# A change to a kernel

A Trainium2 kernel in raw Bass. Each change is traced through the code before it is run; then its result is given, and at the end why.

## The inputs

From the reference program:

~~~python
D_MODEL = 2048
BATCH = 1
SEQ = 256
DEPTH = 2
HEAD_DIM = 128
N_HEADS = D_MODEL // HEAD_DIM
N_HEADS_A = N_HEADS // 2
N_HEADS_B = N_HEADS - N_HEADS_A
N_HEADS_C = N_HEADS
DILATED_CONFIGS = ((128, 1), (512, 4), (2048, 16))
MOBA_BLOCK = 256
MOBA_TOPK = 3
MOBA_Q_CHUNK = 16
FOX_Q_BLOCK = 128
FORGET_BIAS_MEAN = 2.0
ROT_DIM = HEAD_DIM // 4
ROPE_THETA = 500000.0
MEM_TOKENS = 256
MEM_HEADS = 4
MEM_HEAD_DIM = 128
D_FF = ((8 * D_MODEL // 3 + 255) // 256) * 256
CONV_WIDTH = 3
RMS_EPS = 1e-6
N_EVEN = (DEPTH + 1) // 2
N_ODD = DEPTH // 2
kernel_name = "hybrid_dilated_moba_fox_trunk"
_drawn_inputs = setup_inputs
def setup_inputs(seed: int = 0) -> dict:
    key = jax.random.key(seed)
    ks = jax.random.split(key, 24)
    f32 = jnp.float32
    def nrm(k, shape, fan_in):
        return jax.random.normal(k, shape, f32) * (fan_in ** -0.5)
    def gain(k, shape):
        return 1.0 + 0.02 * jax.random.normal(k, shape, f32)
    w_ab = (N_HEADS_A + N_HEADS_B) * HEAD_DIM
    w_c = N_HEADS_C * HEAD_DIM
    w_m = MEM_HEADS * MEM_HEAD_DIM
    x = jax.random.normal(ks[0], (BATCH, SEQ, D_MODEL), f32)
    mem = jax.random.normal(ks[1], (BATCH, MEM_TOKENS, D_MODEL), f32)
    positions = (jax.random.randint(ks[2], (BATCH, 1), 0, 1024, dtype=jnp.int32)
                 + jnp.arange(SEQ, dtype=jnp.int32)[None, :])
    return {
        "x": x,
        "mem": mem,
        "positions": positions,
        "w_in_ab": nrm(ks[3], (N_EVEN, D_MODEL, 3 * w_ab), D_MODEL),
        "w_out_ab": nrm(ks[4], (N_EVEN, w_ab, D_MODEL), w_ab),
        "w_in_c": nrm(ks[5], (N_ODD, D_MODEL, 3 * w_c + N_HEADS_C), D_MODEL),
        "b_f": FORGET_BIAS_MEAN + 0.5 * jax.random.normal(ks[6], (N_ODD, N_HEADS_C), f32),
        "w_out_c": nrm(ks[7], (N_ODD, w_c, D_MODEL), w_c),
        "g_mix_pre": gain(ks[8], (DEPTH, D_MODEL)),
        "g_mix_post": gain(ks[9], (DEPTH, D_MODEL)),
        "g_mem_kv": gain(ks[10], (DEPTH, D_MODEL)),
        "g_mem_pre": gain(ks[11], (DEPTH, D_MODEL)),
        "g_mem_post": gain(ks[12], (DEPTH, D_MODEL)),
        "w_mq": nrm(ks[13], (DEPTH, D_MODEL, w_m), D_MODEL),
        "w_mk": nrm(ks[14], (DEPTH, D_MODEL, w_m), D_MODEL),
        "w_mv": nrm(ks[15], (DEPTH, D_MODEL, w_m), D_MODEL),
        "w_mo": nrm(ks[16], (DEPTH, w_m, D_MODEL), w_m),
        "g_ffn_pre": gain(ks[17], (DEPTH, D_MODEL)),
        "g_ffn_post": gain(ks[18], (DEPTH, D_MODEL)),
        "w_up": nrm(ks[19], (DEPTH, D_MODEL, 2 * D_FF), D_MODEL),
        "conv_w": nrm(ks[20], (DEPTH, CONV_WIDTH, 2 * D_FF), CONV_WIDTH),
        "conv_b": 0.02 * jax.random.normal(ks[21], (DEPTH, 2 * D_FF), f32),
        "w_down": nrm(ks[22], (DEPTH, D_FF, D_MODEL), D_FF),
    }
def setup_inputs(seed=0):
    import zlib
    import numpy as np
    out = dict(_drawn_inputs(seed))
    spreads = {}
    factors = {'g_mix_post': 2.809,
     'g_mem_pre': 3.643,
     'g_mem_post': 3.461,
     'g_ffn_pre': 3.033,
     'g_ffn_post': 4.301,
     'conv_b': 3.005}
    for name, (base, spread) in spreads.items():
        noise = np.random.default_rng([zlib.crc32(name.encode()), seed]).standard_normal(out[name].shape)
        drawn = base * np.exp(spread * noise) if base else spread * noise
        out[name] = __import__('jax').numpy.asarray(drawn.astype(out[name].dtype))
    for name, factor in factors.items():
        out[name] = (out[name] * factor).astype(out[name].dtype)
    return out
~~~

## The kernel

This version passes the check below. Parts that the changes do not touch are left out, as marked.

~~~python
from contextlib import ExitStack
import numpy as np
import concourse.bass as bass
from concourse import mybir
F32 = mybir.dt.float32
F32R = mybir.dt.float32r
I32 = mybir.dt.int32
ALU = mybir.AluOpType
ACT = mybir.ActivationFunctionType
AX = mybir.AxisListType
P = 128
D = 2048
SEQ = 256
HALF = 2
KT = D // P
# ... lines 16 to 21 left out
N = 512
SLAB_KT = 2
# ... lines 24 to 31 left out
D_GROUPS = D // N
FF_GROUPS = D_FF // N
FF_TILES = 2 * FF_KT
CW = 3
# ... lines 36 to 51 left out
def build(nc, x, mem, positions, w_in_ab, w_out_ab, w_in_c, b_f, w_out_c,
# ... lines 53 to 58 left out
    with ctx:
# ... lines 60 to 70 left out
        x_sb = place("x_sb", [P, HALF, D])
# ... lines 72 to 78 left out
        yg = place("yg", [P, HALF, D])
# ... lines 80 to 85 left out
        g_post = place("g_post", [P, 2, N])
# ... lines 87 to 90 left out
        KB = 1024
# ... lines 92 to 96 left out
        x_t = place("x_t", [P, KT, SEQ], at=big_at + 48 * KB)
# ... lines 98 to 132 left out
        minus_half = place("minus_half", [P, HALF])
        half_pi = place("half_pi", [P, 1])
        stats = place("stats", [P, 4, 32])
        acc = ctx.enter_context(nc.psum_tensor("acc", [P, 2, HALF, N], F32))
# ... lines 137 to 139 left out
        def sem(name):
            if name not in made:
                made[name] = ctx.enter_context(nc.semaphore(name))
            return made[name]
        raw_landed = [sem(f"raw_landed_{i}") for i in range(RING)]
        hi_ready = sem("hi_ready")
        lo_ready = sem("lo_ready")
        slab_used = sem("slab_used")
        x_turned_landed = [sem(f"x_turned_landed_{kt}") for kt in range(SLAB_KT)]
        x_turned_landed += [sem(f"x_turned_landed_slab_{s}") for s in range(1, KT // SLAB_KT)]
        zeros_set = sem("zeros_set")
        warmed = sem("warmed")
        m_turned_landed = [sem(f"m_turned_landed_{m}") for m in range(KT // SLAB_KT)]
        x_landed = [sem(f"x_landed_{c}") for c in range(D_GROUPS)]
        ident_landed = sem("ident_landed")
        gains_landed = sem("gains_landed")
        angles_landed = sem("angles_landed")
        first_w = [sem("first_w_landed"), sem("first_w_hi"), sem("first_w_lo")]
        first_a = [sem("first_a_hi"), sem("first_a_lo")]
        out_stored = sem("out_stored")
        PER_LAYER = dict(
            xT=11, a_hi=22, a_lo=22, x_sq=8, xc=4, rstd=1, y_half=4, y_sq=8, yc=6, y_rstd=2, yg_done=8,
            g_landed_0=32, g_landed_1=32, x_new=16,
# ... lines 163 to 169 left out
        def LS(layer, name):
            return sem(name)
        def LV(layer, name, value):
            return sem(name), value + layer * PER_LAYER.get(name, 0)
        def stat(row, a, b):
            return stats[:, row, a:b]
# ... lines 176 to 193 left out
        def y_count(sub, g, h):
            return y_order(sub).index((g, h)) + 1
        SUBS = []
        for L in range(LAYERS):
            SUBS += [("mix", L), ("mem", L), ("ffn", L)]
        PRE = {"mix": 0, "mem": 2, "ffn": 3}
        POST = {"mix": g_mix_post, "mem": g_mem_post, "ffn": g_ffn_post}
        def prev_sub(sub):
            i = SUBS.index(sub)
            return SUBS[i - 1] if i else None
        def S(sub, name):
            return sem(f"{sub[0]}_{name}")
        def SV(sub, name, value):
            before = 0 if sub[0] == "mix" and name in ("x_new", "xT", "a_hi", "a_lo") else PER_LAYER.get(name, 0)
            return sem(f"{sub[0]}_{name}"), value + sub[1] * before
        def gain(sub, kt):
            return gT[:, PRE[sub[0]], sub[1], kt:kt + 1]
        def pair_heads(q):
            return (2 * q, 2 * q + 1) if 0 <= q < HEADS // 2 else ()
        def u_banks(par):
            side = (tp, aux)[par]
            return (acc[:, par, 0, :], acc[:, par, 1, :], side[:, 0, :], side[:, 1, :])
        def u_half(par, k, b):
            at = slice(b * SEQ, (b + 1) * SEQ)
            return acc[:, par, :, at] if k == 0 else (tp, aux)[par][:, :, at]
# ... lines 219 to 224 left out
        def _(sp):
            def slab(n, s, src):
                if not (isinstance(n, int) and n < RING):
                    sp.wait_ge(lo_ready, n - (RING - 1))
                sp.dma_start(raw[:, s], src.rearrange("(j p) n -> p j n", p=P)).then_inc(raw_landed[s], 16)
            def groups(n0, w, cols, slabs):
                for g, c0 in enumerate(cols):
                    for s in range(slabs):
                        n = n0 + g * slabs + s
                        slab(n, n % RING, w[s * SLAB_KT * P:(s + 1) * SLAB_KT * P, c0:c0 + N])
            def groups_loop(n0, w, count, col0, stride, slabs, pair=1):
                with sp.Fori(0, count) as i:
                    for g in range(pair):
                        for s in range(slabs):
                            k = g * slabs + s
# ... lines 240 to 245 stand in the diff
                w_in, w_out = w_ins[L], w_outs[L]
                qkv = n0 + PHASE["qkv"]
                for s in range(GS):
                    if L == 0 and s == 0:
                        sp.dma_start(raw[:, 0, 1, :], w_in[P:2 * P, 0:N]).then_inc(raw_landed[0], 16)
                        continue
                    slab(qkv + s, (qkv + s) % RING, w_in[s * SLAB_KT * P:(s + 1) * SLAB_KT * P, 0:N])
                if L:
                    sp.wait_ge(slab_used, n0)
                small = LS(L, "tables_landed")
                def load_tables():
                    sp.dma_start(masks[:, 0, :], causal_mask).then_inc(small, 16)
                    sp.dma_start(masks[:, 1, :], dilated_mask).then_inc(small, 16)
                    sp.dma_start(convT[:].rearrange("p t c -> p (t c)"), conv[L]).then_inc(small, 16)
# ... lines 260 to 273 left out
                if L:
                    sp.wait_ge(*LV(L, "qk_t", 8))
                    sp.dma_start(wf_raw[:], w_in[:, 3 * D:3 * D + HEADS].rearrange("(t p) n -> p t n", p=P))\
                        .then_inc(small, 16)
                    sp.dma_start(bf_sb[:], b_f[0].rearrange("(h o) -> h o", o=1)).then_inc(small, 16)
                    groups(qkv + 4 * pair + GS, w_in, [9 * N, 10 * N, 11 * N], GS)
                groups(n0 + PHASE["mk"], w_mk[L], [0], GS)
                for g in range(D_GROUPS):
                    groups(n0 + PHASE["out"] + g * GS, w_out, [g * N], GS)
                groups(n0 + PHASE["mq"], w_mq[L], [0], GS)
                groups(n0 + PHASE["mv"], w_mv[L], [0], GS)
                for g in range(D_GROUPS):
                    groups(n0 + PHASE["mo"] + g * MEM_GS, w_mo[L], [g * N], MEM_GS)
                with sp.Fori(0, FF_GROUPS) as i:
                    for g in range(2):
                        for s in range(GS):
                            k = g * GS + s
                            slab(i * (2 * GS) + (n0 + PHASE["up"] + k), k % RING,
                                 w_up[L][s * SLAB_KT * P:(s + 1) * SLAB_KT * P, bass.ds(i * N + g * D_FF, N)])
# ... lines 293 to 300 stand in the diff
        @block.scalar
        def _(act):
            def split(n, s):
                act.wait_ge(raw_landed[s], landed(n, s))
                if not (isinstance(n, int) and n < RING):
                    act.wait_ge(slab_used, n - (RING - 1))
                act.activation(w_hi[:, s], raw[:, s], ACT.Copy).then_inc(hi_ready, 1)
            def landed(n, s):
                if isinstance(n, int):
                    return 16 * (n // RING + 1)
                return (n - s) * (16 // RING) + 16
# ... lines 312 to 315 left out
            def load_x_turned(s):
                act.dma_start(x_t[:, SLAB_KT * s:SLAB_KT * (s + 1), :], x_turned[s]).then_inc(x_turned_landed[s + 1], 16)
            def load_x(c):
                cols = slice(c * N, (c + 1) * N)
                act.dma_start(x_sb[:, :, cols], x[0, :, cols].rearrange("(h p) n -> p h n", p=P)).then_inc(x_landed[c], 16)
# ... lines 321 to 325 left out
            def first_hi(s):
                act.wait_ge(x_turned_landed[s + 1], 16)
                if s == GS - 1:
                    act.wait_ge(warmed, 1)
                for kt in range(SLAB_KT * s, SLAB_KT * (s + 1)):
                    act.activation(a_hi[:, kt, :], x_t[:, kt, :], ACT.Copy, scale=gain(SUBS[0], kt))\
                        .then_inc(first_a[0], 1)
            def norm_hi(sub, i):
                act.wait_ge(*SV(sub, "xT", i + 1))
                for j in range(SLAB_KT):
                    bank, kt, cols = item_tile(sub, i, j)
                    act.activation(a_hi[:, kt, cols], bank, ACT.Copy, scale=gain(sub, kt)).then_inc(S(sub, "a_hi"), 1)
            squared = {"last": None}
            def square(src, h, c, at, scratch, done):
# ... lines 340 to 342 left out
                act.activation(scratch[:], src, ACT.Square, scale=float(D) ** -0.5,
# ... lines 344 to 346 left out
            def x_squares(sub, c):
                if sub == SUBS[0]:
                    act.wait_ge(x_landed[c], 16)
                for h in range(HALF):
                    square(x_sb[:, h, c * N:(c + 1) * N], h, c, (0, 0), junk, S(sub, "x_sq"))
            def gain_chunk(sub, g):
                if g >= 2:
                    act.wait_ge(*SV(sub, "yg_done", y_count(sub, g - 2, 1)))
                elif prev_sub(sub):
                    act.wait_ge(*SV(prev_sub(sub), "yg_done", y_count(prev_sub(sub), 2 + g, 1)))
                row = POST[sub[0]][sub[1]:sub[1] + 1, g * N:(g + 1) * N]
                act.dma_start(g_post[:, g % 2, :], row.to_broadcast([P, N]))\
                    .then_inc(S(sub, f"g_landed_{g % 2}"), 16)
            def start(sub, n):
                if sub == SUBS[0]:
# ... lines 362 to 371 left out
                for s in range(2, GS):
                    if sub == SUBS[0] and s + 3 < GS:
                        load_x_turned(s + 3)
                    if sub == SUBS[0] and s == 4:
                        load_rope()
                    if sub == SUBS[0] and s >= 5:
                        load_x(s - 5)
                    split(n + s + 2, (n + s + 2) % RING)
                    if sub == SUBS[0]:
# ... lines 381 to 384 left out
                    if 2 <= s < 2 + D_GROUPS and sub != SUBS[0]:
                        x_squares(sub, s - 2)
                    if s in (GS - 2, GS - 1) and sub[0] != "ffn" and sub != SUBS[0]:
                        gain_chunk(sub, s - (GS - 2))
            def y_square(sub, g, h, n_done):
                if n_done is None:
                    act.wait_ge(*SV(sub, "y_half", TAIL if g == D_GROUPS - 1 else TAIL - MEM_GS))
                else:
                    act.wait_ge(slab_used, n_done)
                over = sub[0] == "ffn" and (g, h) != (D_GROUPS - 1, 1)
                square(acc[:, g % 2, h, :], h, g, (3, 0), junk_ffn if over else junk, S(sub, "y_sq"))
# ... lines 396 to 405 left out
                ahead(e - 2)
                if sub[0] == "mem":
                    y_square(sub, 2, 1, e - MEM_GS)
                if after:
                    norm_hi(after, 0)
                ahead(e - 1)
                if after:
                    norm_hi(after, 1)
                y_square(sub, 3, 1, e)
            for L in range(LAYERS):
                n0 = L * LAYER_SLABS
# ... lines 417 to 424 stand in the diff
                    act.wait_ge(first_w[0], 16)
                    act.activation(w_hi[:, 0, 0, :], raw[:, 0, 0, :], ACT.Copy).then_inc(first_w[1], 1)
                    act.wait_ge(gains_landed, 16)
                    act.wait_ge(x_turned_landed[0], 16)
                    act.activation(a_hi[:, 0, :], x_t[:, 0, :], ACT.Copy, scale=gain(SUBS[0], 0)).then_inc(first_a[0], 1)
                    act.wait_ge(raw_landed[0], 16)
                    act.activation(w_hi[:, 0, 1, :], raw[:, 0, 1, :], ACT.Copy).then_inc(hi_ready, 1)
                    act.wait_ge(x_turned_landed[1], 16)
                    act.activation(a_hi[:, 1, :], x_t[:, 1, :], ACT.Copy, scale=gain(SUBS[0], 1)).then_inc(first_a[0], 1)
                    load_x_turned(2)
                    split(1, 1)
# ... lines 436 to 438 left out
                def qk_evac(G, par):
                    act.wait_ge(slab_used, G * GS + (n0 + PHASE["qkv"] + GS))
                    act.wait_ge(*SV(mix, "rstd", 1))
                    if not (isinstance(G, int) and G < 2):
                        act.wait_ge(*LV(L, "qk_t", G - 1))
                    act.activation(qk_stage[:, par, 0, :], acc[:, par, 0, :], ACT.Copy,
                                   scale=stat(1, 0, 1)).then_inc(LS(L, "qk_ev_a"), 1)
                def qk_store(G):
                    act.wait_ge(*LV(L, "qk_t", G + 1))
                    act.activation(qkT[:, bass.ds(G * 4, 2), :],
                                   tp[:, 0, :].rearrange("p (a b) -> p a b", a=2), ACT.Copy)\
# ... lines 450 to 457 left out
                def first_group(n):
                    for s in range(GS):
# ... lines 460 to 463 left out
                        if s == 3:
                            act.wait_ge(sem("angles"), 1)
                            act.activation(sin_t[:], ang[:, 4], ACT.Sin).then_inc(sem("tables"), 1)
                            act.activation(cos_t[:], ang[:, 5], ACT.Sin, bias=half_pi[:], scale=-1.0)\
                                .then_inc(sem("tables"), 1)
# ... lines 469 to 481 left out
                def v_evac(vg):
                    act.wait_ge(slab_used, n0 + PHASE["qkv"] + (9 + vg) * GS)
                    act.activation(v_sb[:, 0, vg * N:(vg + 1) * N], acc[:, vg % 2, 0, :], ACT.Copy,
                                   scale=stat(1, 0, 1)).then_inc(LS(L, "v_ev_a"), 1)
                def load_mem(c):
                    act.dma_start(mem_in[:], mem[0, :, c * N:(c + 1) * N].rearrange("(h p) n -> p h n", p=P))\
                        .then_inc(sem("mem_landed"), 16)
# ... lines 489 to 491 left out
                def mem_step(q):
# ... lines 493 to 496 left out
                    if not 0 <= q < 4 * D_GROUPS:
                        return
                    c, r = q // 4, q % 4
                    if r in (1, 2):
                        m = 2 * c + r - 1
                        act.wait_ge(m_turned_landed[m], 16 * (L + 1))
                        for j in range(SLAB_KT):
                            kt = SLAB_KT * m + j
                            act.activation(m_hi[:, kt, :], m_t[:, kt, :], ACT.Copy,
                                           scale=gT[:, 1, L, kt:kt + 1]).then_inc(LS(L, "m_hi"), 1)
                    if r == 2 and L == 0:
                        act.wait_ge(sem("mem_landed"), 16 * (c + 1))
                        for h in range(HALF):
                            square(mem_in[:, h, :], h, c, (0, 8), junk, sem("mem_sq"))
                        if c + 1 < D_GROUPS:
                            act.wait_ge(sem("mem_sq"), HALF * (c + 1))
                            load_mem(c + 1)
                for vg in range(4):
                    for s in range(GS):
# ... lines 516 to 522 left out
                        if L and vg == 1 and s == 2:
                            act.wait_ge(*LV(L, "tables_landed", 16 * 5))
                            act.activation(wf_hi[:], wf_raw[:], ACT.Copy).then_inc(LS(L, "wf_hi"), 1)
                        if L and vg == 2 and s == 4:
                            act.wait_ge(*LV(L, "fg", 3))
                            act.activation(fabs[:], fabs[:], ACT.Exp, scale=-1.0).then_inc(LS(L, "fe"), 1)
# ... lines 529 to 532 left out
                def o_hi(h):
                    act.wait_ge(*LV(L, "o_t", h + 1))
                    act.activation(a_hi[:, h, :], acc[:, 1, h % 2, 0:SEQ], ACT.Copy).then_inc(LS(L, "o_hi"), 1)
# ... lines 536 to 542 left out
                def prob_store(h):
# ... lines 544 to 546 left out
                    act.activation(probT[:, h % 2, :], aux[:, h % 2, 0:W0 + W1], ACT.Copy).then_inc(LS(L, "p_st"), 1)
# ... lines 548 to 555 left out
                def m_evac(n_done, par, dst, scale, done):
                    act.wait_ge(slab_used, n_done)
                    act.activation(dst[:, 0, :], acc[:, par, 0, :], ACT.Copy, scale=scale).then_inc(done, 1)
                n = n0 + PHASE["mk"]
                for s in range(GS):
# ... lines 561 to 564 left out
                    if s == GS - 1:
                        act.wait_ge(sem("m_rstd"), 1)
                        m_evac(n + GS, 0, mk_stage, stat(1, 2, 3), LS(L, "m_ev_a"))
                    ahead(n + s)
                def y_group(sub, g, s, slabs, n):
# ... lines 570 to 572 left out
                    if 1 <= g < D_GROUPS - 1 and s == 1:
                        gain_chunk(sub, g + 1)
                def m_store(k, dst):
                    act.wait_ge(*LV(L, "mqk_t", k + 1))
                    act.activation(dst[:, 0:2, :], aux[:, 0, :].rearrange("p (a b) -> p a b", a=2), ACT.Copy)\
                        .then_inc(LS(L, "mqk_st_a"), 1)
                n = n0 + PHASE["out"]
                for g in range(D_GROUPS):
                    for s in range(GS):
                        y_group(mix, g, s, GS, n)
                        if g * GS + s >= D_GROUPS * GS - TAIL:
                            continue
# ... lines 585 to 594 left out
                def m_probs(h):
                    act.wait_ge(*LV(L, "m_max", h + 1))
                    for t in range(HALF):
                        act.activation(mprob[:, h, t * SEQ:(t + 1) * SEQ], tp[:, h % 2, t * SEQ:(t + 1) * SEQ],
                                       ACT.Exp, scale=SCALE, bias=stats[:, 2, 8 * h + 2 + t:8 * h + 3 + t],
                                       accum_out=stats[:, 2, 8 * h + 4 + t:8 * h + 5 + t])\
                            .then_inc(LS(L, "m_exp"), 1)
                def m_prob_store(h):
                    act.wait_ge(*LV(L, "mp_t", h + 1))
                    act.activation(mprobT[:, h, :], aux[:, h % 2, :], ACT.Copy).then_inc(LS(L, "mp_st"), 1)
                n = n0 + PHASE["mv"]
                for s in range(GS):
                    if s == 0:
                        act.wait_ge(*SV(mm, "rstd", 1))
                        m_evac(n, 0, mq_stage, stat(1, 0, 1), LS(L, "m_ev_a"))
# ... lines 610 to 617 left out
                act.activation(mv_sb[:, 0, :], acc[:, 1, 0, :], ACT.Copy, scale=stat(1, 2, 3)).then_inc(LS(L, "m_ev_a"), 1)
                for h in range(MEM_HEADS):
                    act.wait_ge(*LV(L, "mo_t", h + 1))
                    act.activation(a_hi[:, h, :], m_out(h), ACT.Copy).then_inc(LS(L, "mo_hi"), 1)
                n = n0 + PHASE["mo"]
                for g in range(2):
                    for s in range(MEM_GS):
                        y_group(mm, g, s, MEM_GS, n)
                        if g * MEM_GS + s < D_GROUPS * MEM_GS - TAIL:
# ... lines 627 to 630 left out
                def u_evac():
                    act.wait_ge(slab_used, n0 + PHASE["up"] + GS)
                    act.activation(u_stage[:, 0, :], acc[:, 0, 0, :], ACT.Copy, scale=stat(1, 0, 1))\
                        .then_inc(LS(L, "u_ev_a"), 1)
                def u_copy(G, dst, par):
                    act.wait_ge(slab_used, G * GS + (n0 + PHASE["up"] + GS))
                    if not (isinstance(G, int) and G < 2):
                        act.wait_ge(*LV(L, "conv_done", (G - 1) * 8))
                    for k in range(2):
                        act.activation(dst[:, 2 * k:2 * k + 2, :], u_half(par, k, 1), ACT.Copy)\
                            .then_inc(LS(L, "u_cp"), 1)
                def conv_tap(G, src, dst, par, i):
# ... lines 643 to 649 left out
                    for j in range(4):
                        c = i * 4 + (j + par * FF_KT)
                        act.activation(dst[:, j, :], src(j), ACT.Identity,
                                       scale=tap(CW - 1, c), bias=tap(CW, c)).then_inc(LS(L, "tap_a"), 1)
# ... lines 654 to 658 left out
                def hid_hi_part(i):
                    act.wait_ge(*LV(L, "prod", i + 1))
                    act.activation(hid_hi[:, bass.ds(i * 4, 4), :], conv_val[:], ACT.Copy).then_inc(LS(L, "hid_hi"), 1)
# ... lines 662 to 668 left out
                def up_pair(i, n, first):
                    for q in range(GS if first else 0, 2 * GS):
                        if not first:
                            val_tail(i - 1, q)
                        if q == GS:
                            if first:
                                act.wait_ge(*SV(ffn, "rstd", 1))
# ... lines 676 to 686 left out
                    up_pair(i, i * (2 * GS) + n, False)
                n = n0 + PHASE["down"]
                for g in range(D_GROUPS):
                    for s in range(FF_GS):
                        if g == 0:
                            val_tail(FF_GROUPS - 1, s)
                            if s in (8, 9):
                                act.wait_ge(*LV(L, "u_done", 2 * FF_GROUPS - 1))
                                gain_chunk(ffn, s - 8)
                        y_group(ffn, g, s, FF_GS, n)
# ... lines 697 to 702 stand in the diff
                dve.wait_ge(hi_ready, n + 1)
                dve.tensor_tensor(w_lo[:, s], raw[:, s], w_hi[:, s].bitcast(F32), ALU.subtract).then_inc(lo_ready, 1)
            def ahead(n, s=None):
                if isinstance(n, int) and n + AHEAD >= TOTAL_SLABS:
                    return
                split(n + AHEAD, (n + AHEAD) % RING if s is None else (s + AHEAD) % RING)
            def add_y(before, h, x0, width, done):
                dve.wait_ge(*SV(before, "y_rstd", h + 1))
                dve.wait_ge(*SV(before, "yg_done", y_count(before, 3, h)))
                xs = x_sb[:, h, x0:x0 + width]
                dve.scalar_tensor_tensor(out=xs, in0=yg[:, h, x0:x0 + width], scalar=stat(1, 4 + h, 5 + h),
                                         in1=xs, op0=ALU.mult, op1=ALU.add).then_inc(done, 1)
            def norm_add(sub, i):
                s, hs = item(sub, i)
                if prev_sub(sub):
                    for h in hs:
                        add_y(prev_sub(sub), h, s * SLAB_KT * P, SLAB_KT * P, S(sub, "x_new"))
            def first_lo(a, b):
                if b == KT:
                    dve.wait_ge(warmed, 1)
                for kt in range(a, b):
                    dve.wait_ge(first_a[0], kt + 1)
                    dve.scalar_tensor_tensor(out=a_lo[:, kt, :], in0=x_t[:, kt, :], scalar=gain(SUBS[0], kt),
                                             in1=a_hi[:, kt, :].bitcast(F32), op0=ALU.mult, op1=ALU.subtract)\
                        .then_inc(first_a[1], 1)
            def norm_lo(sub, i):
                dve.wait_ge(*SV(sub, "a_hi", SLAB_KT * (i + 1)))
                for j in range(SLAB_KT):
                    bank, kt, cols = item_tile(sub, i, j)
                    dve.scalar_tensor_tensor(out=a_lo[:, kt, cols], in0=bank, scalar=gain(sub, kt),
                                             in1=a_hi[:, kt, cols].bitcast(F32),
                                             op0=ALU.mult, op1=ALU.subtract).then_inc(S(sub, "a_lo"), 1)
            def y_gain(sub, g, h):
                dve.wait_ge(*SV(sub, f"g_landed_{g % 2}", 16 * (g // 2 + 1)))
                dve.wait_ge(*SV(sub, "y_sq", y_count(sub, g, h)))
                dve.tensor_tensor(yg[:, h, g * N:(g + 1) * N], acc[:, g % 2, h, :], g_post[:, g % 2, :], ALU.mult)\
                    .then_inc(S(sub, "yg_done"), 1)
            def angles():
# ... lines 741 to 747 left out
                chain = sem("angle_steps")
# ... lines 749 to 754 left out
                for h in range(HALF):
                    then(dve.tensor_scalar(ang[:, 0, h, :], invf[:], pos_f[:, h:h + 1], None, ALU.mult))
                then(dve.tensor_scalar(ang[:, 1], ang[:, 0], 1.0 / two_pi, None, ALU.mult))
                then(dve.tensor_scalar(ang[:, 2], ang[:, 1], magic, None, ALU.add))
                then(dve.tensor_scalar(ang[:, 1], ang[:, 2], -magic, None, ALU.add))
                for k, (c, a, b) in enumerate(((c1, 0, 2), (c2, 2, 3), (c3, 3, 2), (c4, 2, 3))):
                    then(dve.scalar_tensor_tensor(out=ang[:, b], in0=ang[:, 1], scalar=-c, in1=ang[:, a],
                                                  op0=ALU.mult, op1=ALU.add))
                edge = float(np.nextafter(np.float32(np.pi), np.float32(0)))
                then(dve.tensor_scalar(ang[:, 4], ang[:, 3], edge, -edge, ALU.min, ALU.max))
                then(dve.tensor_scalar(ang[:, 2], ang[:, 4], -1.0, None, ALU.mult))
                dve.tensor_tensor(ang[:, 5], ang[:, 2], ang[:, 4], ALU.max).then_inc(sem("angles"), 1)
            def start(sub, n):
                if sub == SUBS[0]:
# ... lines 769 to 785 left out
                for s in range(2, GS):
                    if sub != SUBS[0] and 2 * LEAD + s < ITEMS:
                        norm_add(sub, 2 * LEAD + s)
                    split(n + s + 2, (n + s + 2) % RING)
                    if sub == SUBS[0]:
# ... lines 791 to 794 left out
            def tail(sub, after, e):
                ahead(e - 4)
                if sub[0] == "mem":
                    for h in range(HALF):
                        y_gain(sub, 1, h)
                ahead(e - 3)
                if sub[0] == "mem":
                    y_gain(sub, 2, 0)
                y_gain(sub, 3, 0)
# ... lines 804 to 806 left out
                if sub[0] == "mem":
                    y_gain(sub, 2, 1)
# ... lines 809 to 811 left out
                y_gain(sub, 3, 1)
            dve.memset(a_lo[:, KT - 1, :].bitcast(F32), 0.0).then_inc(zeros_set, 1)
            dve.memset(minus_half[:], -0.5).then_inc(sem("consts"), 1)
            dve.memset(half_pi[:], float(np.pi / 2)).then_inc(sem("consts"), 1)
            for L in range(LAYERS):
# ... lines 817 to 832 left out
                def qk_evac(G, par):
                    dve.wait_ge(slab_used, G * GS + (n0 + PHASE["qkv"] + GS))
                    dve.wait_ge(*SV(mix, "rstd", 1))
# ... lines 836 to 839 left out
                    if L == 0:
                        if isinstance(G, int) and G == 0:
                            dve.wait_ge(sem("tables"), 2)
# ... lines 843 to 846 left out
                        for h in range(HALF):
                            c = cos_t[:, h:h + 1, :].to_broadcast([P, 4, ROT_HALF])
                            sn = sin_t[:, h:h + 1, :].to_broadcast([P, 4, ROT_HALF])
                            for k, (r, f) in enumerate(((r1, c), (r2, sn), (r2, c), (r1, sn))):
                                dve.tensor_tensor(rope_t[:, k, h], r[:, h], f, ALU.mult).then_inc(LS(L, "rope"), 1)
                        dve.wait_ge(*LV(L, "rope", G * 10 + 8))
                        dve.tensor_tensor(r1, rope_t[:, 0], rope_t[:, 1], ALU.subtract).then_inc(LS(L, "rope"), 1)
                        dve.tensor_tensor(r2, rope_t[:, 2], rope_t[:, 3], ALU.add).then_inc(LS(L, "rope"), 1)
# ... lines 855 to 880 left out
                def v_evac(vg):
                    dve.wait_ge(slab_used, n0 + PHASE["qkv"] + (9 + vg) * GS)
                    dve.tensor_scalar(v_sb[:, 1, vg * N:(vg + 1) * N], acc[:, vg % 2, 1, :], stat(1, 1, 2), None,
                                      ALU.mult).then_inc(LS(L, "v_ev_d"), 1)
                def mem_step(q):
                    if 0 <= q < 4 * D_GROUPS and q % 4 in (1, 2):
                        m = 2 * (q // 4) + q % 4 - 1
                        dve.wait_ge(*LV(L, "m_hi", SLAB_KT * (m + 1)))
                        for j in range(SLAB_KT):
                            kt = SLAB_KT * m + j
                            dve.scalar_tensor_tensor(out=m_lo[:, kt, :], in0=m_t[:, kt, :],
                                                     scalar=gT[:, 1, L, kt:kt + 1], in1=m_hi[:, kt, :].bitcast(F32),
                                                     op0=ALU.mult, op1=ALU.subtract).then_inc(LS(L, "m_lo"), 1)
                for vg in range(4):
                    for s in range(GS):
# ... lines 896 to 906 left out
                        if L and vg == 1 and s == 6:
# ... lines 908 to 911 left out
                            dve.tensor_tensor(fones[:], aux[0:HEADS, 0, 0:SEQ], fabs[:], ALU.mult).then_inc(LS(L, "fg_st"), 1)
                            dve.wait_ge(*LV(L, "fg_st", 2))
                            dve.tensor_scalar(fz[:], fones[:], bf_sb[:], None, ALU.add).then_inc(fg, 1)
                            dve.tensor_scalar(fneg[:], fones[:], bf_sb[:], 0.0, ALU.add, ALU.min).then_inc(fg, 1)
                            dve.wait_ge(fg, 2)
                            dve.scalar_tensor_tensor(out=fabs[:], in0=fneg[:], scalar=-2.0, in1=fz[:],
                                                     op0=ALU.mult, op1=ALU.add).then_inc(fg, 1)
# ... lines 919 to 922 left out
                        if L and vg == 3 and s == 1:
# ... lines 924 to 928 left out
                            dve.tensor_tensor_scan(fneg[:], fones[:], fz[:], 0.0, ALU.mult, ALU.add).then_inc(fg, 1)
                            dve.wait_ge(fg, 5)
                            dve.tensor_scalar(fbias[:], fneg[:], 1.0 / SCALE, None, ALU.mult).then_inc(fg, 1)
# ... lines 932 to 974 left out
                def m_evac(n_done, par, dst, scale, done):
                    dve.wait_ge(slab_used, n_done)
                    dve.tensor_scalar(dst[:, 1, :], acc[:, par, 1, :], scale, None, ALU.mult).then_inc(done, 1)
                n = n0 + PHASE["mk"]
                for s in range(GS):
# ... lines 980 to 983 left out
                    if s == GS - 1:
                        dve.wait_ge(sem("m_rstd"), 1)
# ... lines 986 to 1007 left out
                def m_scores(h):
# ... lines 1009 to 1013 left out
                    dve.tensor_scalar(stats[:, 2, o + 2:o + 4], stats[:, 2, o:o + 2], -SCALE, None, ALU.mult)\
                        .then_inc(LS(L, "m_max"), 1)
                def m_normalise(h):
# ... lines 1017 to 1020 left out
                    for t in range(HALF):
                        pr = mprob[:, h, t * SEQ:(t + 1) * SEQ]
                        dve.tensor_scalar(pr, pr, stats[:, 2, o + 6 + t:o + 7 + t], None, ALU.mult)\
                            .then_inc(LS(L, "mp"), 1)
                n = n0 + PHASE["mv"]
                for s in range(GS):
                    if s == 0:
                        dve.wait_ge(*SV(mm, "rstd", 1))
                        m_evac(n, 0, mq_stage, stat(1, 1, 2), LS(L, "m_ev_d"))
# ... lines 1030 to 1036 left out
                m_evac(n + GS, 1, mv_sb, stat(1, 3, 4), LS(L, "m_ev_d"))
# ... lines 1038 to 1042 left out
                for g in range(2):
                    for s in range(MEM_GS):
                        if g and s == 0:
                            for h in range(HALF):
                                y_gain(mm, g - 1, h)
# ... lines 1048 to 1051 left out
                def u_evac():
                    dve.wait_ge(slab_used, n0 + PHASE["up"] + GS)
                    dve.tensor_scalar(u_stage[:, 1, :], acc[:, 0, 1, :], stat(1, 1, 2), None, ALU.mult)\
# ... lines 1055 to 1058 left out
                def u_add(G, dst, par):
                    for k in range(2):
                        d = dst[:, 2 * k:2 * k + 2, :]
                        dve.wait_ge(*LV(L, "u_cp", G * 2 + (k - 1)))
                        dve.tensor_tensor(d, u_half(par, k, 0), d, ALU.add).then_inc(LS(L, "u_sum"), 1)
                def u_scale(G, dst):
# ... lines 1065 to 1067 left out
                    dve.tensor_tensor(dst[:], dst[:], rstd_row[:].to_broadcast([P, 4, SEQ]), ALU.mult)\
                        .then_inc(LS(L, "u_done"), 1)
                def conv_taps(G, src, dst, par, i):
                    for j in range(4):
# ... lines 1072 to 1075 left out
                        dve.scalar_tensor_tensor(out=o[:, 1:SEQ], in0=u[:, 0:SEQ - 1], scalar=convT[:, 1, bass.ds(c, 1)],
                                                 in1=o[:, 1:SEQ], op0=ALU.mult, op1=ALU.add)\
                            .then_inc(LS(L, "conv_done"), 1)
                    for j in range(4):
# ... lines 1080 to 1083 left out
                        dve.scalar_tensor_tensor(out=o[:, 2:SEQ], in0=u[:, 0:SEQ - 2], scalar=convT[:, 0, bass.ds(c, 1)],
                                                 in1=o[:, 2:SEQ], op0=ALU.mult, op1=ALU.add)\
                            .then_inc(LS(L, "conv_done"), 1)
                def val_tail(i, q):
# ... lines 1088 to 1093 left out
                    if q == 4:
                        dve.wait_ge(*LV(L, "silu", i + 1))
                        dve.wait_ge(*LV(L, "conv_done", i * 16 + 16))
                        dve.tensor_tensor(conv_val[:], conv_gate[:], conv_val[:], ALU.mult).then_inc(LS(L, "prod"), 1)
# ... lines 1098 to 1102 left out
                def up_pair(i, n, first):
                    for q in range(GS if first else 0, 2 * GS):
                        if not first:
                            val_tail(i - 1, q)
                        if q == GS:
                            if first:
                                dve.wait_ge(*SV(ffn, "rstd", 1))
# ... lines 1110 to 1125 left out
                for g in range(D_GROUPS):
                    for s in range(FF_GS):
                        if g == 0:
                            val_tail(FF_GROUPS - 1, s)
                        if g and s == 0:
                            for h in range(HALF):
                                y_gain(ffn, g - 1, h)
                        if g * FF_GS + s < D_GROUPS * FF_GS - TAIL:
                            ahead(n + g * FF_GS + s)
                if L + 1 < LAYERS:
                    tail(ffn, ("mix", L + 1), n + D_GROUPS * FF_GS)
# ... lines 1137 to 1146 stand in the diff
                row, k = at
                return lambda h=None: stats[:, row, k:k + 2] if h is None else stats[:, row, k + h:k + h + 1]
            def rstd(layer, row, at, to, chain, done):
                g = [two((row, at + 2 * c)) for c in range(D_GROUPS)]
                t = [two((1, 16 + 2 * k)) for k in range(3)]
                pool.tensor_tensor(t[0](), g[0](), g[1](), ALU.add).then_inc(chain, 1)
                pool.wait_ge(chain, 4 * layer + 1)
                pool.tensor_tensor(t[1](), t[0](), g[2](), ALU.add).then_inc(chain, 1)
                pool.wait_ge(chain, 4 * layer + 2)
                pool.tensor_tensor(t[0](), t[1](), g[3](), ALU.add).then_inc(chain, 1)
                pool.wait_ge(chain, 4 * layer + 3)
                pool.tensor_scalar(t[2](), t[0](), EPS, None, ALU.add).then_inc(chain, 1)
                pool.wait_ge(chain, 4 * layer + 4)
                pool.tensor_tensor(two((1, to))(), t[2](), minus_half[:], ALU.pow).then_inc(done, 1)
            def y_rstd(sub):
                g = [two((3, 2 * c)) for c in range(D_GROUPS)]
                t = [two((1, 22 + 2 * k)) for k in range(4)]
                chain, c0 = SV(sub, "yc", 0)
                pool.wait_ge(*SV(sub, "y_sq", y_count(sub, 1, 1)))
                pool.tensor_tensor(t[0](), g[0](), g[1](), ALU.add).then_inc(chain, 1)
                pool.wait_ge(chain, c0 + 1)
                pool.tensor_scalar(t[1](), t[0](), EPS, None, ALU.add).then_inc(chain, 1)
                pool.wait_ge(chain, c0 + 2)
                for h in range(HALF):
                    pool.wait_ge(*SV(sub, "y_sq", y_count(sub, 2, h)))
                    pool.tensor_tensor(t[2](h), t[1](h), g[2](h), ALU.add).then_inc(chain, 1)
                    pool.wait_ge(chain, c0 + 3 + 2 * h)
                    pool.wait_ge(*SV(sub, "y_sq", y_count(sub, 3, h)))
                    pool.tensor_tensor(t[3](h), t[2](h), g[3](h), ALU.add).then_inc(chain, 1)
                    pool.wait_ge(chain, c0 + 4 + 2 * h)
                    pool.tensor_tensor(two((1, 4))(h), t[3](h), minus_half[:, 0:1], ALU.pow)\
                        .then_inc(S(sub, "y_rstd"), 1)
            def x_rstd(sub):
                pool.wait_ge(*SV(sub, "x_sq", HALF * 4))
                rstd(sub[1], 0, 0, 0, S(sub, "xc"), S(sub, "rstd"))
            pool.wait_ge(sem("consts"), 2)
            for L in range(LAYERS):
                x_rstd(("mix", L))
                if L == 0:
                    pool.wait_ge(sem("mem_sq"), HALF * 4)
                    rstd(0, 0, 8, 2, sem("mc"), sem("m_rstd"))
                y_rstd(("mix", L))
                x_rstd(("mem", L))
# ... lines 1190 to 1195 stand in the diff
                for j in range(SLAB_KT):
                    last = tile_products(h, slot, par, j, k0 + j, kts, hi, lo, (ready[0], ready[1] + j) if ready else None)
                return last
            def tile_products(h, slot, par, j, kt, kts, hi, lo, ready=None):
                rows = slice(h * P, (h + 1) * P)
                o = acc[:, par, h, :]
                if ready:
                    pe.wait_ge(*ready)
                pe.matmul(o, hi[:, kt, rows], w_hi[:, slot, j, :], start=(kt == 0), stop=False)
                pe.matmul(o, hi[:, kt, rows], w_lo[:, slot, j, :], start=False, stop=False)
                return pe.matmul(o, lo[:, kt, rows], w_hi[:, slot, j, :], start=False, stop=(kt == kts - 1))
            def slab(n, slot, par, k0, kts, hi, lo, ready=None):
# ... lines 1208 to 1210 left out
                last.then_inc(slab_used, 1)
            def slab_turned(n, slot, par, k0):
                pe.wait_ge(lo_ready, n + 1)
                def wide():
                    for j in range(SLAB_KT):
                        kt = k0 + j
                        both = a_hl[:, kt].rearrange("p a b -> p (a b)")
                        for f, bank in enumerate(u_banks(par)):
                            last = pe.matmul(bank, w_hi[:, slot, j, f * P:(f + 1) * P], both, start=(kt == 0),
                                             stop=(kt == KT - 1))
                    return last
                def narrow():
                    for j in range(SLAB_KT):
                        kt = k0 + j
                        for f, bank in enumerate(u_banks(par)):
                            last = pe.matmul(bank[:, SEQ:2 * SEQ], w_lo[:, slot, j, f * P:(f + 1) * P], a_hi[:, kt, :],
# ... lines 1227 to 1234 left out
                last.then_inc(slab_used, 1)
# ... lines 1236 to 1242 left out
            def norm_turn(sub, i):
                s, hs = item(sub, i)
                pe.wait_ge(*SV(sub, "x_new", added(sub, i)))
                if i >= 4:
                    pe.wait_ge(*SV(sub, "a_lo", SLAB_KT * (i - 3)))
                for j in range(SLAB_KT):
                    to, kt, _ = item_tile(sub, i, j)
                    for k, h in enumerate(hs):
                        last = pe.transpose(to[:, k * P:(k + 1) * P], x_sb[:, h, kt * P:(kt + 1) * P], ident[:])
                last.then_inc(S(sub, "xT"), 1)
            def a_ready(sub, i):
                return SV(sub, "a_lo", SLAB_KT * i + 1)
            def start(sub, n):
                if sub == SUBS[0]:
                    for j in range(SLAB_KT):
                        pe.wait_ge(*((first_w[1], hi_ready)[j], 1))
                        pe.wait_ge(first_a[0], j + 1)
                        for h in range(HALF):
                            pe.matmul(acc[:, 0, h, :], a_hi[:, j, h * P:(h + 1) * P], w_hi[:, 0, j, :],
                                      start=(j == 0), stop=False)
                        pe.wait_ge(*((first_w[2], lo_ready)[j], 1))
                        for h in range(HALF):
                            pe.matmul(acc[:, 0, h, :], a_hi[:, j, h * P:(h + 1) * P], w_lo[:, 0, j, :],
                                      start=False, stop=False)
                        pe.wait_ge(first_a[1], j + 1)
                        for h in range(HALF):
                            last = pe.matmul(acc[:, 0, h, :], a_lo[:, j, h * P:(h + 1) * P], w_hi[:, 0, j, :],
                                             start=False, stop=False)
                    last.then_inc(slab_used, 1)
                    for s in range(1, GS):
# ... lines 1273 to 1277 left out
                        last.then_inc(slab_used, 1)
                    return
                for s in range(LEAD if sub != SUBS[0] else 0):
# ... lines 1281 to 1284 left out
                for s in range(LEAD if sub != SUBS[0] else 0):
                    half_slab(1, (n + s) % RING, 0, SLAB_KT * s, KT, a_hi, a_lo, a_ready(sub, LEAD + s))\
                        .then_inc(slab_used, 1)
# ... lines 1288 to 1292 left out
            def tail(sub, after, e, kts, hi, lo):
                per = kts // SLAB_KT
                for h in range(HALF):
                    for k in range(TAIL):
                        at = D_GROUPS * per - TAIL + k
# ... lines 1298 to 1303 left out
                        last.then_inc(slab_used if h else S(sub, "y_half"), 1)
                        if h and k and after:
                            norm_turn(after, k - 1)
            def y_free(sub, g):
                if g >= 2:
                    done = HALF * D_GROUPS if g > D_GROUPS else y_count(sub, g - 2, 1)
                    pe.wait_ge(*SV(sub, "y_sq", done))
                    pe.wait_ge(*SV(sub, "yg_done", done))
# ... lines 1312 to 1315 left out
            for L in range(LAYERS):
# ... lines 1317 to 1476 left out
                for h in range(HALF):
                    for s in (GS - 2, GS - 1):
# ... lines 1479 to 1483 left out
                        if h:
                            last.then_inc(slab_used, 1)
# ... lines 1486 to 1510 left out
                def row_turn():
                    pe.wait_ge(*SV(ffn, "rstd", 1))
# ... lines 1513 to 1592 left out
~~~

## The check

Each version is built for the chip and then run in the instruction-level simulator with its race detector on. The run must end, and the outputs must be finite and agree with the reference within bounds. A version can fail by a data race, a semaphore race, a deadlock, NaN or inf, wrong values, a read of memory that it has not written, or a refusal by the build. The simulator fills memory that was never written with NaN and refuses most reads of bytes that still belong to an earlier tile.

## Change 1, to the kernel above

~~~diff
--- before.py
+++ after.py
@@ -240,6 +240,7 @@
                             slab(i * (pair * slabs) + (n0 + k), k % RING,
                                  w[s * SLAB_KT * P:(s + 1) * SLAB_KT * P, bass.ds(i * stride + (col0 + g * N), N)])
             sp.dma_start(raw[:, 0, 0, :], w_in_ab[0][0:P, 0:N]).then_inc(first_w[0], 16)
+            sp.dma_start(x_t[:, 0, :], x_turned[0, :, 0, :]).then_inc(x_turned_landed[0], 16)
             w_ins, w_outs = (w_in_ab[0], w_in_c[0]), (w_out_ab[0], w_out_c[0])
             for L in range(LAYERS):
                 n0 = L * LAYER_SLABS
@@ -293,8 +294,11 @@
                 for g in range(D_GROUPS):
                     groups(n0 + PHASE["down"] + g * FF_GS, w_down[L], [g * N], FF_GS)
             for h in range(HALF):
-                for c in range(D_GROUPS):
-                    sp.wait_ge(sem("final_x"), D_GROUPS * h + c + 1)
+                for c in ((0, 1, 2, 3), (0, 1, 3, 2))[h]:
+                    if h and c == 3:
+                        sp.wait_ge(sem("final_x_pool"), 1)
+                    else:
+                        sp.wait_ge(sem("final_x"), D_GROUPS * h + c + 1)
                     sp.dma_start(out[0, h * P:(h + 1) * P, c * N:(c + 1) * N], x_sb[:, h, c * N:(c + 1) * N])\
                         .then_inc(out_stored, 16)
             sp.wait_ge(out_stored, 16 * HALF * D_GROUPS)
@@ -417,8 +421,7 @@
                 mix, mm, ffn = ("mix", L), ("mem", L), ("ffn", L)
                 if L == 0:
                     act.dma_start(gT[:].rearrange("p a l k -> p (a l k)"), gains).then_inc(gains_landed, 16)
-                    for kt in range(SLAB_KT):
-                        act.dma_start(x_t[:, kt, :], x_turned[0, :, kt, :]).then_inc(x_turned_landed[kt], 16)
+                    act.dma_start(x_t[:, 1, :], x_turned[0, :, 1, :]).then_inc(x_turned_landed[1], 16)
                     load_x_turned(1)
                     act.wait_ge(zeros_set, 1)
                     act.activation(junk[:, 0:1], a_lo[:, KT - 1, 0:1].bitcast(F32), ACT.Copy)
@@ -697,6 +700,9 @@
                         if g * FF_GS + s < D_GROUPS * FF_GS - TAIL:
                             ahead(n + g * FF_GS + s)
                 tail(ffn, ("mix", L + 1) if L + 1 < LAYERS else None, n + D_GROUPS * FF_GS)
+            act.wait_ge(*SV(SUBS[-1], "y_rstd", 2))
+            act.wait_ge(*SV(SUBS[-1], "yg_done", y_count(SUBS[-1], 3, 1)))
+            act.activation(yg[:, 1, 3 * N:], yg[:, 1, 3 * N:], ACT.Copy, scale=stat(1, 5, 6)).then_inc(sem("final_scaled"), 1)
         @block.vector
         def _(dve):
             def split(n, s):
@@ -1137,10 +1143,13 @@
             e = TOTAL_SLABS
             ahead(e - 4)
             ahead(e - 3)
-            for h in range(HALF):
-                y_gain(SUBS[-1], 3, h)
-                for c in range(D_GROUPS):
-                    add_y(SUBS[-1], h, c * N, N, sem("final_x"))
+            last = SUBS[-1]
+            y_gain(last, 3, 0)
+            for c in range(D_GROUPS):
+                add_y(last, 0, c * N, N, sem("final_x"))
+            y_gain(last, 3, 1)
+            for c in range(D_GROUPS - 1):
+                add_y(last, 1, c * N, N, sem("final_x"))
         @block.gpsimd
         def _(pool):
             def two(at):
@@ -1190,6 +1199,9 @@
                 y_rstd(("mem", L))
                 x_rstd(("ffn", L))
                 y_rstd(("ffn", L))
+            pool.wait_ge(sem("final_scaled"), 1)
+            xs = x_sb[:, 1, 3 * N:]
+            pool.tensor_tensor(xs, yg[:, 1, 3 * N:], xs, ALU.add).then_inc(sem("final_x_pool"), 1)
         @block.tensor
         def _(pe):
             def half_slab(h, slot, par, k0, kts, hi, lo, ready=None):
~~~

### Trace

1. The diff, in order.
 - SP: new load of `x_t[:, 0, :]` after the first weight load, incrementing `x_turned_landed[0]` by 16.
 - SP output loop: the h=1 order becomes 0, 1, 3, 2; column 3 waits on new `final_x_pool`.
 - Scalar start: the two-trip load loop becomes one load of `x_t[:, 1, :]` on `x_turned_landed[1]`.
 - Scalar end: two waits, then an in-place scaled Copy of `yg[:, 1, 3N:]`, incrementing new `final_scaled`.
 - Vector end: the same gains and adds, minus the add for h=1, c=3; new local name `last`.
 - Pool end: wait on `final_scaled`, add into `x_sb[:, 1, 3N:]`, increment `final_x_pool`.

2. Initial loads. The removed loop issued kt=0 and kt=1 on semaphores 0 and 1, 16 each. Now SP issues kt=0 and Scalar issues kt=1, with the same source slices `x_turned[0, :, kt, :]` and [128, 256] destinations. Each semaphore still receives 16 once from this pair. `load_x_turned(s)` increments index s+1, so `load_x_turned(1)` uses index 2 and does not touch 0 or 1. No semaphore is shared by two of these DMAs.

3. Could a reader of `x_t[:, 0, :]` have relied on Scalar issuing the load? Scalar reads it after `act.wait_ge(x_turned_landed[0], 16)`. Vector's `first_lo` waits `first_a[0], kt + 1`, and for kt=0 that increment comes from the Scalar copy that had itself waited. The Trainium skill, on DMA, says issue order on a queue gives no completion order and only the full 16 means landed; both readers rest on the full count, directly or through Scalar. Later reuse of that region is still behind those reads. SP's load waits on nothing, so no cycle can form. This closes.

4. Scalar end, first wait. `SV(SUBS[-1], "y_rstd", 2)` with sub ("ffn", 1) gives 2 + 1*2 = 4. Pool's `y_rstd(("ffn", L))` increments `ffn_y_rstd` twice a layer, h=0 then h=1, so value 4 is the layer 1, h=1 pow. It writes `two((1, 4))(1)`, which is `stats[:, 1, 5:6]`. The Copy takes `stat(1, 5, 6)`, the same column that `add_y` uses for h=1. Right data, right count.

5. Second wait. `yg_done` is 8 per layer, so the value is 8 + `y_count(ffn, 3, 1)`. The body of `y_order` is left out. Vector's own order in the down phase is: at g=1 both halves of group 0, at g=2 group 1, at g=3 group 2 (6 increments), then `y_gain(last, 3, 0)` as 7 and `y_gain(last, 3, 1)` as 8. PER_LAYER's 8 matches, and the tail squares (3, 1) last. The wait is for 16, met only by the gain that writes `yg[:, 1, 1536:2048]`. (3, 1) is both gained and squared last, so its position is 8.

6. Does the in-place Copy race with Vector's remaining adds? Those are `range(D_GROUPS - 1)`, c=0, 1, 2, reading `yg[:, 1, 0:1536]`. Scalar writes columns 1536 to 2047. The h=0 adds use the other half of `yg`. Disjoint. Is the operation legal? ACT.Copy with a [P, 1] scale already occurs as `scale=stat(1, 0, 1)`; source and destination are fp32 SBUF with identical access patterns, so each element is read before its own write.

7. Pool add. Inputs are `yg[:, 1, 3N:]` and `x_sb[:, 1, 3N:]`, output `x_sb`: all SBUF, so the rule that GpSimd cannot touch PSUM is kept. `yg` is ordered by `final_scaled` >= 1, incremented by the Copy itself. The Trainium skill, on GPSIMD, warns that a Pool instruction may read stale bytes from partitions that another core wrote in the previous Pool instruction; the preceding Pool work writes `stats`, which this add does not read.

8. Is the residual in `x_sb[:, 1, 3N:]` complete for Pool? Its last writer is Vector's `norm_add` into ffn layer 1, incrementing `ffn_x_new`. The PE waits `x_new` in `norm_turn` before transposing every item; those transposes feed `a_hi`, `a_lo` and the up and down products. Scalar's `y_square` waits on down-phase PE results, and Pool's `y_rstd` waits on `y_sq`. So Pool is behind the write through x_new, PE, Scalar and y_sq. The Scalar chain into `final_scaled` gives the same order.

9. Earlier readers of that slice: the PE transposes finish before `xT`, which `norm_hi` awaits; Scalar's `x_squares` increments `x_sq`, and `x_rstd(("ffn", L))` awaits `HALF * 4` plus earlier layers. Both are behind Pool before the new write. Vector's remaining adds touch h=1 columns 0 to 1535 only. No WAR hazard stays open.

10. `final_x` counts. Vector increments 4 times for h=0 and 3 for h=1, total 7. SP waits 1, 2, 3, 4 for h=0. For h=1: c=0 waits 4+0+1 = 5, c=1 waits 6, c=3 waits `final_x_pool` 1, c=2 waits 4+2+1 = 7. Each value names the add of its column, and nothing waits for 8. The stores are still 8, so `out_stored` reaches 128; only the total is awaited.

11. Deadlock? Scalar's new waits follow its final `tail`, whose `y_square(sub, 3, 1, e)` supplies the last y_sq. Pool's pow needs that y_sq, and Vector's `y_gain(last, 3, 1)` needs it plus the landed gain, issued long before. The h=0 adds in front of that gain need y_rstd for h=0, which Pool emits before waiting on h=1. Pool waits for `final_scaled` only after all its `y_rstd` calls. The chain is Scalar square, Pool pow and Vector gain, Scalar Copy, Pool add, SP store: acyclic.

12. Vector's adds have two SBUF inputs while Pool reads SBUF. The Trainium skill, on SBUF, describes an exclusive port lock: one blocks until the other ends, which costs time only. Both inputs of each instruction start at partition 0, so the different-quadrant hang does not arise.

13. Names and values. `last` in the Vector function is assigned before its uses, and no printed Vector line reads that name earlier. The two semaphores use the lazy `sem(name)`, as `final_x` does; the total with two more cannot be given because names are left out. Numerically, (yg*rstd) then + x is the same product and sum that `scalar_tensor_tensor` formed, differing by fp32 rounding at most.

14. Weighing: no fault found. The riskiest new access is Pool's read and write of `x_sb[:, 1, 3N:]`, closed by `pool.wait_ge(sem("final_scaled"), 1)` together with the `y_sq` and `x_sq` waits before it. Residual doubt lies in the omitted `y_order` and the semaphore total. The version is forecast to pass.

Verdict before the run: it passes the check (chance of passing: 93 in 100).

### Result

The version passed the check. It also gave the right result on a Trainium2 chip.

## Why change 1 passed

A near version failed with a data race:

~~~text
PsumBankConflict: PSUM bank conflict (core 0): DVE READ(acc) and the earlier Activation READ(acc) both use PSUM bank 3, partitions 0-31, and nothing orders them: the earlier instruction is Activation instruction #1693 and engine DVE is only synchronized with Activation instructions through #1692.
Prior Instruction I-4830 : ACT Activation wait:S[ffn_y_sq]>=15 out=[dt.float32@junk_97_set:[[512, 128], [1, 512]], dt.float32@stats_107_set+103:[[128, 128], [1, 1]]] in=[dt.float32@acc_set+1536:[[2048, 128], [1, 512]], 0, 0.02209708691207961, 0] func=ActivationFunctionType.Square  update:S[ffn_y_sq]++1
[cut]
~~~

From that version to this one:

~~~diff
--- before.py
+++ after.py
@@ -701,4 +701,7 @@
                             ahead(n + g * FF_GS + s)
                 tail(ffn, ("mix", L + 1) if L + 1 < LAYERS else None, n + D_GROUPS * FF_GS)
+            act.wait_ge(*SV(SUBS[-1], "y_rstd", 2))
+            act.wait_ge(*SV(SUBS[-1], "yg_done", y_count(SUBS[-1], 3, 1)))
+            act.activation(yg[:, 1, 3 * N:], yg[:, 1, 3 * N:], ACT.Copy, scale=stat(1, 5, 6)).then_inc(sem("final_scaled"), 1)
         @block.vector
         def _(dve):
@@ -1145,12 +1148,5 @@
             for c in range(D_GROUPS):
                 add_y(last, 0, c * N, N, sem("final_x"))
-            dve.wait_ge(slab_used, e)
-            dve.wait_ge(*SV(last, "g_landed_1", 32))
-            dve.tensor_tensor(yg[:, 1, 3 * N:], acc[:, 1, 1, :], g_post[:, 1, :], ALU.mult).then_inc(S(last, "yg_done"), 1)
-            dve.wait_ge(*SV(last, "yc", 5))
-            dve.wait_ge(*SV(last, "y_sq", y_count(last, 3, 1)))
-            dve.tensor_tensor(stat(1, 29, 30), stat(1, 27, 28), stat(3, 7, 8), ALU.add).then_inc(sem("final_sum"), 1)
-            dve.wait_ge(sem("final_sum"), 1)
-            dve.tensor_tensor(stat(1, 5, 6), stat(1, 29, 30), minus_half[:, 0:1], ALU.add).then_inc(S(last, "y_rstd"), 1)
+            y_gain(last, 3, 1)
             for c in range(D_GROUPS - 1):
                 add_y(last, 1, c * N, N, sem("final_x"))
@@ -1185,6 +1181,4 @@
                     pool.tensor_tensor(t[2](h), t[1](h), g[2](h), ALU.add).then_inc(chain, 1)
                     pool.wait_ge(chain, c0 + 3 + 2 * h)
-                    if sub == SUBS[-1] and h:
-                        continue
                     pool.wait_ge(*SV(sub, "y_sq", y_count(sub, 3, h)))
                     pool.tensor_tensor(t[3](h), t[2](h), g[3](h), ALU.add).then_inc(chain, 1)
@@ -1206,7 +1200,5 @@
                 x_rstd(("ffn", L))
                 y_rstd(("ffn", L))
-            last = SUBS[-1]
-            pool.wait_ge(*SV(last, "y_rstd", 2))
-            pool.wait_ge(*SV(last, "yg_done", y_count(last, 3, 1)))
+            pool.wait_ge(sem("final_scaled"), 1)
             xs = x_sb[:, 1, 3 * N:]
             pool.tensor_tensor(xs, yg[:, 1, 3 * N:], xs, ALU.add).then_inc(sem("final_x_pool"), 1)
~~~

The easiest break is at the end of Vector's work. There the last group's product reads `acc[:, 1, 1, :]`, the bank that Scalar's final square also reads. This version calls `y_gain(last, 3, 1)`. Its `dve.wait_ge(*SV(sub, "y_sq", y_count(sub, g, h)))` holds the multiply until that square has finished.

The near version replaced the call with `dve.wait_ge(slab_used, e)` and a gain wait. It read `acc` before its own `y_sq` wait. The message shows the pair: the Activation Square at `acc_set+1536` (par 1, h 1, bank 3) waits for `S[ffn_y_sq]>=15` and then increments it. The DVE read was ordered only through #1692, one Activation instruction short of #1693.

The rule comes from the message and from the Trainium skill's PSUM page: two engines may not use one bank and quadrant unordered, two reads included.

The new Scalar and Pool steps are chained behind this. The Copy waits for `y_rstd` 4 and `yg_done` 16, and the Pool add waits for `final_scaled`. Vector's remaining adds stop at column 1535.

The trace in hindsight. The forecast was right. Steps 4 to 10 decide the new Copy and Pool add. Step 11 names the `y_sq` need of `y_gain(last, 3, 1)`, but only as a deadlock link; the PSUM bank shared with the square, which the near version broke, was never examined. Recounted: `y_rstd` 2 + 2 = 4, `yg_done` 8 + 8 = 16, `final_x` 4 + 3 = 7, `out_stored` 8 × 16 = 128. Step 5 leaned on the left-out `y_order`; the printed wait for 15 before the last square supports its position 8. Step 13 left the semaphore total open, and the build settles it. Step 3's remark on later reuse of `x_t` rested on left-out lines; the clean race check settles it in the simulator.

To carry over. When a kernel's tail is reordered to shorten it, check that every Vector read and Scalar read of the same PSUM bank and quadrant are still ordered, one waiting for the other, since two reads conflict too. A wait for the matmul alone does not order them.
